# A change to a kernel

A Trainium2 kernel in Tile. Each change is traced through the code before it is run; then its result is given, and at the end why.

## The inputs

From the reference program:

~~~python
D_MODEL = 1024
BATCH = 1
SEQ = 512
DEPTH = 2
DEC_BATCH = 8
DEC_SEQ = 8
PAST_LEN = 4096
PAGE_SIZE = 128
MIX_W = D_MODEL
ATTN_W = MIX_W // 2
HEAD_DIM = 64
N_HEADS = ATTN_W // HEAD_DIM
N_KV_HEADS = 2
GROUP = N_HEADS // N_KV_HEADS
KV_W = N_KV_HEADS * HEAD_DIM
LRU_W = MIX_W - ATTN_W
N_LRU_BLOCKS = 8
LRU_BLOCK = LRU_W // N_LRU_BLOCKS
CONV_WIDTH = 4
RG_C = 8.0
WINDOW = 128
Q_BLOCK = 128
D_FF = ((8 * D_MODEL // 3 + 127) // 128) * 128
N_MOD = 9
FFN_RES = 0.5
IN_COLS = ATTN_W + 2 * KV_W + 2 * LRU_W
SPLITS = (ATTN_W, ATTN_W + KV_W, ATTN_W + 2 * KV_W, ATTN_W + 2 * KV_W + LRU_W)
RMS_EPS = 1e-6
NEG_INF = -1e30
kernel_name = 'hymba_rglru_swa_sink_alibi_macaron_adaln_step'
_drawn_inputs = setup_inputs
def setup_inputs(seed: int = 0) -> dict:
    key = jax.random.key(seed)
    ks = list(jax.random.split(key, 40))
    def nrm(shape, scale):
        return jax.random.normal(ks.pop(), shape, jnp.float32) * scale
    u = jax.random.uniform(ks.pop(), (DEPTH, LRU_W), jnp.float32, minval=0.9, maxval=0.999)
    a_base = u ** (1.0 / RG_C)
    lru_lambda = jnp.log(a_base) - jnp.log1p(-a_base)
    return {
        'x_prompt': nrm((BATCH, SEQ, D_MODEL), 1.0),
        'x_sample': nrm((DEC_BATCH, DEC_SEQ, D_MODEL), 1.0),
        'cache_k': nrm((DEPTH, DEC_BATCH, WINDOW, N_KV_HEADS, HEAD_DIM), 1.0),
        'cache_v': nrm((DEPTH, DEC_BATCH, WINDOW, N_KV_HEADS, HEAD_DIM), 1.0),
        'state_conv': nrm((DEPTH, DEC_BATCH, CONV_WIDTH - 1, LRU_W), 1.0),
        'state_lru': nrm((DEPTH, DEC_BATCH, LRU_W), 0.5),
        'c_prompt': nrm((BATCH, D_MODEL), 1.0),
        'c_sample': nrm((DEC_BATCH, D_MODEL), 1.0),
        'w_ada': nrm((DEPTH, D_MODEL, N_MOD * D_MODEL), 0.02),
        'b_ada': nrm((DEPTH, N_MOD * D_MODEL), 0.02),
        'w1_gate': nrm((DEPTH, D_MODEL, D_FF), D_MODEL ** -0.5),
        'w1_up': nrm((DEPTH, D_MODEL, D_FF), D_MODEL ** -0.5),
        'w1_down': nrm((DEPTH, D_FF, D_MODEL), D_FF ** -0.5),
        'w_in': nrm((DEPTH, D_MODEL, IN_COLS), D_MODEL ** -0.5),
        'q_gain': 1.0 + nrm((DEPTH, HEAD_DIM), 0.05),
        'k_gain': 1.0 + nrm((DEPTH, HEAD_DIM), 0.05),
        'sinks': nrm((DEPTH, N_HEADS), 0.5),
        'conv_w': nrm((DEPTH, CONV_WIDTH, LRU_W), CONV_WIDTH ** -0.5),
        'conv_b': nrm((DEPTH, LRU_W), 0.02),
        'w_rg': nrm((DEPTH, N_LRU_BLOCKS, LRU_BLOCK, LRU_BLOCK), LRU_BLOCK ** -0.5),
        'b_rg': nrm((DEPTH, LRU_W), 0.02),
        'w_ig': nrm((DEPTH, N_LRU_BLOCKS, LRU_BLOCK, LRU_BLOCK), LRU_BLOCK ** -0.5),
        'b_ig': nrm((DEPTH, LRU_W), 0.02),
        'lru_lambda': lru_lambda,
        'beta_attn': 1.0 + nrm((DEPTH, ATTN_W), 0.05),
        'beta_lru': 1.0 + nrm((DEPTH, LRU_W), 0.05),
        'w_out': nrm((DEPTH, MIX_W, D_MODEL), MIX_W ** -0.5),
        'w2_gate': nrm((DEPTH, D_MODEL, D_FF), D_MODEL ** -0.5),
        'w2_up': nrm((DEPTH, D_MODEL, D_FF), D_MODEL ** -0.5),
        'w2_down': nrm((DEPTH, D_FF, D_MODEL), D_FF ** -0.5),
    }
def setup_inputs(seed=0):
    import zlib
    import numpy as np
    out = dict(_drawn_inputs(seed))
    spreads = {}
    factors = {'q_gain': 4.65,
     'b_rg': 8.0,
     'b_ig': 7.903,
     'beta_attn': 2.945,
     'beta_lru': 3.219,
     'sinks': 3.888}
    for name, (base, spread) in spreads.items():
        noise = np.random.default_rng([zlib.crc32(name.encode()), seed]).standard_normal(out[name].shape)
        drawn = base * np.exp(spread * noise) if base else spread * noise
        out[name] = __import__('jax').numpy.asarray(drawn.astype(out[name].dtype))
    for name, factor in factors.items():
        out[name] = (out[name] * factor).astype(out[name].dtype)
    return out
~~~

## The kernel

This version passes the check below. Parts that the changes do not touch are left out, as marked.

~~~python
from contextlib import ExitStack
import numpy as np
import concourse.bass as bass
import concourse.bacc as bacc
import concourse.tile as tile
from concourse import mybir
from concourse.bass_utils import run_bass_kernel_spmd
from concourse.masks import make_identity
F32 = mybir.dt.float32
F32R = mybir.dt.float32r
I32 = mybir.dt.int32
AF = mybir.ActivationFunctionType
ALU = mybir.AluOpType
AX = mybir.AxisListType
PSUM = bass.MemoryType.PSUM
P = 128
D = 1024
KT = D // P
SEQ = 512
DEPTH = 2
NB = 8
TS = 8
NS = NB * TS
NT = NS + SEQ
HALF = NT // 2
DFF = 2816
FT = DFF // P
GROUPS = ((4, 4, 4, 2, 4, 4), (2, 4, 4, 4, 4, 4))
NA = (1, 4)
START = 8
ADA0 = 3
PLAIN = ((2, 1), (1, 1))
LATE = (0, 0)
T3POOL = True
ADA_AT = (0, 3, 6, 9)
HD = 64
NH = 8
NKV = 2
G = 4
W = 128
LW = 512
LC = LW // P
QB = SEQ // W
CW = 4
EPS = 1e-6
NSEQ = 1 + NB
NEG = -1e33
MAGIC = 0x5F3759DF
SLOT = 608
STEPS = (1, 4)
PEND = ((1, 3), 0)
MA1 = (0, 2)
CF = (19, 2, 2, 1, 1, 2, 1, 1, 0, 3, 2, 0, 1, 1, 0, 0, 1, 0, 2, 1, 0, 0, 1, 1, 1, 1, 1, 0, 0, 1, 1, 0, 1, 1, 1, 0, 1, 0, 2, 0, 0, 3, 1, 0, 0, 1, 2, 0)
WCUT = (2, 2)
HEAD = 2
HOLDW = True
E1, E2, E3 = True, ((2, 4), (0, 2), (0, 1), ()), 6
GATE0 = 0
SCAN = 22
LAG = 2
ROWS = [NS] + [P] * QB
COLS = [0] + [NS + n * W for n in range(QB)]
POOLK = ((2, 5, 7), (6, 7), (1, 6))
ACCP = ((), (), ())
MERGEP = (0, 1, 2)
SMUL = (0, 1)
TURN = (0, 1)
ATC = (0, 0)
QMUL = (0, 1, 0, 1)
KVC = (0, 1)
GELU_C = 0.7978845608028654
GELU_A = (0.044715 * GELU_C) ** 0.5
R_CW, R_CB, R_BR, R_BI, R_LAM, R_BL, R_SL, R_SC, R_BA, R_QG = 0, 8, 10, 12, 14, 16, 18, 34, 82, 84
NR = 86
def slope(h):
    return 2.0 ** (-8.0 * (h + 1) / NH)
def dist_tables():
    i = np.arange(W)[:, None]
    j = np.arange(2 * W)[None, :]
    d = W + i - j
    prompt = np.where((d >= 0) & (d <= W), -d, NEG).astype(np.float32)
    rows = np.arange(P)
    b4, g, t = rows // 32, rows // 8 % 4, rows % 8
    sample = np.full((2, P, W + NS), NEG, np.float32)
    j = np.arange(W)[None, :]
    d = W + t[:, None] - j
    near = np.where(d <= W, -d, NEG)
    cb, cj = np.arange(NS) // TS, np.arange(NS) % TS
    slopes = np.zeros((P, NKV + G), np.float32)
    slopes[:, NKV:] = np.where(g[:, None] == np.arange(G), 0.0, NEG)
    for bq in range(2):
        sample[bq, :, :W] = near
        own = (cb[None, :] == (4 * bq + b4)[:, None]) & (cj[None, :] <= t[:, None])
        sample[bq, :, W:] = np.where(own, -(t[:, None] - cj[None, :]), NEG)
    for kv in range(NKV):
        slopes[:, kv] = [-slope(kv * G + x) for x in g]
    qscale = np.zeros((P, G), np.float32)
    for kv in range(NKV):
        for x in range(G):
            qscale[kv * HD:(kv + 1) * HD, x] = HD ** -0.5 / slope(kv * G + x)
    return prompt, sample, slopes, qscale
class Norm:
    def __init__(self, net, srcs, width, out, pooled=()):
        self.net, self.srcs, self.width, self.out, self.mm, self.pooled = net, srcs, width, out, net.mm, pooled
    def add(self, i, bank=None):
        net, nc = self.net, self.net.nc
        if i == 0:
            self.acc = net.t("acc", [P, HALF])
            nc.scalar.activation(self.acc, self.srcs[0], AF.Square)
            return
        sq = net.t("sq", [P, HALF]) if bank is None else bank[:, :HALF]
        nc.scalar.activation(sq, self.srcs[i], AF.Square)
        r = (nc.gpsimd if i in self.pooled else nc.vector).tensor_tensor(self.acc, self.acc, sq, ALU.add)
        return None if i in self.pooled else r
    def reduce(self):
        net, nc, q = self.net, self.net.nc, 96
        self.rep = net.ps("nrm")
        for c in range(3):
            self.mm(self.rep[:q, HALF + c:HALF + c + 1], self.acc[:, c * q:(c + 1) * q], net.ones[:, 0:1], start=True, stop=True)
        var = net.t("tiny", [P, 16])
        nc.vector.tensor_scalar(var[:q, :3], self.rep[:q, HALF:HALF + 3], 1.0 / self.width, EPS, ALU.mult, ALU.add)
        y = net.newton(var[:q, :3], (q, 3))
        self.dgs = []
        for c in range(3):
            dg = net.t("diag", [P, P])[:, :q]
            nc.scalar.mul(dg[:q, :], net.ident[:q, :q], y[:, c:c + 1])
            self.dgs.append(dg)
    def finish(self):
        net, q = self.net, 96
        for c, dg in enumerate(self.dgs):
            self.mm(self.rep[:, c * q:(c + 1) * q], net.ones[:q, :], dg[:q, :], start=True, stop=True)
        self.out(self.rep)
class Net:
    def __init__(self, tc, ctx, I, O):
        self.tc, self.nc, self.I, self.O = tc, tc.nc, I, O
        self.cp = ctx.enter_context(tc.tile_pool(name="cp", bufs=1))
        self.sp = ctx.enter_context(tc.tile_pool(name="sp", bufs=1))
        self.pp = ctx.enter_context(tc.tile_pool(name="pp", bufs=1, space=PSUM))
        self.n = self.adan = 0
        self.flip = 0
        self.last = self.room = self.tail = self.hold = self.parts = None
        self.done = {}
        self.now, self.cur, self.queue, self.ended = 0, None, [], []
    BUFS = {"t": 14, "u": 12, "P": 4, "pT": 3, "raw": 4, "wh": 4, "wl": 4, "hn": 4, "sq": 2, "acc": 2, "nt": 3, "mod": 2,
            "tiny": 8, "blk": 1, "diag": 3, "kv0": 1, "pack": 1, "sm": 16, "qs": 1}
    BANKS = {"mm": 3, "sc": 2, "tp": 1, "pv": 1, "nrm": 1}
    def t(self, tag, shape, dt=F32):
        self.n += 1
        return self.sp.tile(shape, dt, tag=tag, name=f"{tag}_{self.n}", bufs=self.BUFS[tag])
    def slot(self, shape, dt=F32, tag="t"):
        n = 1
        for s in shape[1:]:
            n *= s
        tl = self.t(tag, [P, {"t": SLOT, "u": NT}.get(tag, 512)], dt)
        v = tl[:shape[0], :n]
        if len(shape) == 3:
            v = v.rearrange("p (a b) -> p a b", b=shape[2])
        return v
    def ps(self, tag="mm"):
        self.n += 1
        return self.pp.tile([P, 512], F32, tag=tag, name=f"ps_{tag}_{self.n}", bufs=self.BANKS[tag])
    def const(self, name, shape, dt=F32):
        return self.cp.tile(shape, dt, name=name, tag=name)
    def order(self, first, second):
        self.tc.add_manual_dep(second.ins, first.ins.name, mybir.DependencyInfo(
            mybir.DependencyClass.NoSync, mybir.DependencyReason.DATA), reason="order")
    def pin(self, r):
        if self.last is not None:
            self.tc.add_manual_dep(r.ins, self.last, mybir.DependencyInfo(
                mybir.DependencyClass.NoSync, mybir.DependencyReason.DATA), reason="order")
        self.last = r.ins.name
        return r
    def mm(self, *a, **k):
        return self.pin(self.nc.tensor.matmul(*a, **k))
    def tr(self, *a, **k):
        return self.pin(self.nc.tensor.transpose(*a, **k))
    def copy(self, out, in_):
        self.flip ^= 1
        if self.flip:
            self.nc.vector.tensor_copy(out, in_)
        else:
            self.nc.scalar.copy(out, in_)
    def split(self, hi, lo, src, pool=False):
        a = self.nc.scalar.copy(hi, src)
        b = (self.nc.gpsimd if pool else self.nc.vector).tensor_tensor(lo, src, hi.bitcast(F32), ALU.subtract)
        if self.hold:
            self.order(self.hold[0], a)
            if not pool:
                self.order(self.hold[1], b)
        return a, b
    def mm3(self, out, ws, xs, pin=False, mid=None):
        n = len(ws)
        mm = self.mm if pin else self.nc.tensor.matmul
        for k, ((wh, wl), (xh, xl)) in enumerate(zip(ws, xs)):
            if mid and k == n // 2:
                mid()
            mm(out, wh, xh, start=(k == 0), stop=False)
            mm(out, wh, xl, start=False, stop=False)
            mm(out, wl, xh, start=False, stop=(k == n - 1))
    def prod(self, out, w, x, start, stop):
        self.mm(out, w[0], x[0], start=start, stop=False)
        self.mm(out, w[0], x[1], start=False, stop=False)
        self.mm(out, w[1], x[0], start=False, stop=stop)
    def open_w(self, srcs):
        ws = []
        for tag, src in zip("ttur", srcs):
            w = []
            if tag == "r":
                raw = self.t("raw", [P, 2, 2, 4, P], F32R)
            for kh in range(2):
                hi, lo = [raw[:, kh, i] if tag == "r" else self.slot([P, 4, P], F32R, tag) for i in range(2)]
                self.split(hi, lo, src[:, 4 * kh:4 * kh + 4, :], True)
                w += [(hi[:, k, :], lo[:, k, :]) for k in range(4)]
            ws.append(w)
        return ws
    def open_ffn(self, l, ws):
        raws = self.load_pair(l, ws, 0)
        return self.open_w([r[:, :, j * P:(j + 1) * P] for j in range(2) for r in raws])
    def open_mixer(self, l):
        raws = [self.win(l, 768 + ch * 256) for ch in range(2)]
        return self.open_w([r[:, :, j * P:(j + 1) * P] for r in raws for j in range(2)])
# ... lines 222 to 237 left out
        nc, I = self.nc, self.I
# ... lines 239 to 251 left out
        pst = self.ps("tp")
# ... lines 253 to 260 left out
        pb = self.ps("tp")
# ... lines 262 to 264 left out
    def first_load(self, l, q):
        out = []
        for s in range(2):
            c0 = s * D + q * 256
            pieces = []
            for k, n in [(0, KT)] if q in (0, 3) else [(k, 2) for k in range(0, KT, 2)]:
                raw = self.t("raw", [P, 2048]).rearrange("p (k c) -> p k c", c=256) if n == KT else \
                    self.slot([P, 2, 256], tag="tu"[s])
                self.nc.sync.dma_start(raw, self.I["w_ada"][l].rearrange("(k p) f -> p k f", p=P)[:, k:k + n, c0:c0 + 256])
                pieces += [raw[:, i, :] for i in range(n)]
            out.append(pieces)
        return out
    def ada_first(self, l, loads):
        nc = self.nc
        mod = self.mods[l]
        for q, raws in enumerate(loads):
# ... lines 281 to 289 left out
            tp = self.ps("tp")
            self.tr(tp[:, :P], ev[:, :P], self.ident)
            out = mod[:, :16, :].rearrange("p (a r) s -> p a r s", a=2)[:, :, 2 * q:2 * q + 2, :]
            nc.vector.tensor_tensor(
                out, tp[:, :P].rearrange("p (a r s) -> p a r s", a=2, s=32)[:, :, :, :NSEQ],
                self.badaT[:, l, :16].rearrange("p (a r) -> p a r", a=2)[:, :, 2 * q:2 * q + 2].unsqueeze(3)
                .to_broadcast([P, 2, 2, NSEQ]), ALU.add)
            sc = mod[:, 8 + 2 * q:10 + 2 * q, :]
            nc.vector.tensor_scalar(sc, sc, 1.0, None, ALU.add)
            yield
    def load_x(self):
        nc, I = self.nc, self.I
        self.xT = self.const("xT", [P, KT, NT])
        self.ss = self.t("tiny", [P, 16])[:, :5]
        nc.gpsimd.memset(self.ss, 1.0)
        for t in range(5):
            rows, col = (NS, 0) if t == 0 else (P, NS + (t - 1) * P)
            xr = self.t("wl", [P, D]) if t == 0 else self.t("hn", [P, 4, NT]).rearrange("p a b -> p (a b)")[:, :D]
            src = I["x_sample"].rearrange("b t d -> (b t) d") if t == 0 else I["x_prompt"][0, (t - 1) * P:t * P, :]
            nc.sync.dma_start(xr[:rows, :], src)
            sq = self.t("wh", [P, D])
            nc.scalar.activation(sq[:rows, :], xr[:rows, :], AF.Square, accum_out=self.ss[:rows, t:t + 1])
            for kh in range(2):
                pt = self.ps(("mm", "sc")[kh])
                for k in range(4):
                    self.tr(pt[:, k * P:k * P + rows], xr[:rows, (kh * 4 + k) * P:(kh * 4 + k + 1) * P],
                                        self.ident[:rows, :rows])
                self.copy(self.xT[:, kh * 4:kh * 4 + 4, col:col + rows],
                          pt.rearrange("p (k c) -> p k c", c=P)[:, :, :rows])
    def first_norm(self):
        nc = self.nc
        nc.vector.tensor_scalar(self.ss, self.ss, 1.0 / D, EPS, ALU.mult, ALU.add)
        y = self.newton(self.ss, (P, 5))
        reps = [self.ps(tag) for tag in ("tp", "nrm")]
        for t in range(5):
            r = ROWS[t]
            dg = self.t("diag", [P, P])
            if t % 2:
                nc.scalar.mul(dg[:r, :r], self.ident[:r, :r], y[:r, t:t + 1])
            else:
                nc.vector.tensor_scalar(dg[:r, :r], self.ident[:r, :r], y[:r, t:t + 1], None, ALU.mult)
            for h in range(2):
                c0, c1 = max(COLS[t], h * HALF), min(COLS[t] + r, (h + 1) * HALF)
                if c0 < c1:
                    self.mm(reps[h][:, c0 - h * HALF:c1 - h * HALF], self.ones[:r, :], dg[:r, c0 - COLS[t]:c1 - COLS[t]],
                            start=True, stop=True)
        self.reps = []
        for ps in reps:
            self.reps.append(self.t("sq", [P, HALF]))
            nc.scalar.copy(self.reps[-1], ps[:, :HALF])
    def params(self):
        nc, I = self.nc, self.I
        R = self.slot([P, SLOT])[:NR, :LW]
        nc.gpsimd.memset(R, 0.0)
        q = nc.sync
        for r, nm in ((R_CB, "conv_b"), (R_BR, "b_rg"), (R_BI, "b_ig"), (R_LAM, "lru_lambda"), (R_BL, "beta_lru")):
            q.dma_start(R[r:r + DEPTH, :], I[nm])
        q.dma_start(R[R_CW:R_CW + 8, :], I["conv_w"].rearrange("l t w -> (l t) w"))
        q.dma_start(R[R_SL:R_SL + 2 * NB, :], I["state_lru"].rearrange("l b w -> (l b) w"))
        q.dma_start(R[R_SC:R_SC + 6 * NB, :], I["state_conv"].rearrange("l b t w -> (l b t) w"))
        for kv in range(NKV):
            q.dma_start(R[R_BA:R_BA + DEPTH, :].rearrange("p (g k d) -> p g k d", k=NKV, d=HD)[:, :, kv, :],
                        I["beta_attn"].rearrange("p (k g d) -> p k g d", g=G, d=HD)[:, kv])
            q.dma_start(R[R_QG:R_QG + DEPTH, kv * HD:(kv + 1) * HD], I["q_gain"])
        self.PT = self.const("PT", [P, LC, NR])
        ptp = self.ps("tp")
        for c in range(LC):
            nc.tensor.transpose(ptp[:, c * NR:(c + 1) * NR], R[:, c * P:(c + 1) * P], self.ident[:NR, :NR])
        nc.vector.tensor_copy(self.PT, ptp[:, :LC * NR].rearrange("p (c r) -> p c r", r=NR))
        lam = self.PT[:, :, R_LAM:R_LAM + DEPTH]
        def c8(name):
            return self.const(name, [P, LC, DEPTH])
        y, s, s2, acc, mx = c8("sy"), c8("ss"), c8("ss2"), c8("sacc"), c8("smx")
        nc.vector.scalar_tensor_tensor(y, lam, -1.0, lam, ALU.mult, ALU.min)
        nc.scalar.activation(y, y, AF.Exp)
# ... lines 365 to 384 left out
        self.kg = self.const("kg", [P, DEPTH, HD])
# ... lines 386 to 408 left out
    def ada_steps(self, l, first=0):
# ... lines 410 to 413 left out
        for cg in range(first, 5):
# ... lines 415 to 428 left out
            tp = self.ps("tp")
# ... lines 430 to 432 left out
            nc.vector.tensor_tensor(
                mod[:, k0:k0 + kn, :].rearrange("p (j i) s -> p i j s", i=nt),
                tp[:, :nt * P].rearrange("p (i j s) -> p i j s", j=4, s=32)[:, :, :, :NSEQ],
                self.badaT[:, l, k0:k0 + kn].rearrange("p (j i) -> p i j", i=nt).unsqueeze(3).to_broadcast([P, nt, 4, NSEQ]),
                ALU.add)
            if cg in (0, 2, 3):
                a = mod[:, k0 + (0 if cg == 2 else 8):k0 + (8 if cg == 2 else 16), :]
                nc.vector.tensor_scalar(a, a, 1.0, None, ALU.add)
            else:
                a = mod[:, k0:k0 + 8, :]
                nc.vector.tensor_scalar(a, a, 0.5, None, ALU.mult)
            yield
    def ada(self, n):
        for _ in range(n):
            if next(self.adaq, "end") == "end":
                return
            self.adan += 1
    def newton(self, var, shape):
        nc = self.nc
        y = self.t("tiny", [P, 16])
        t = self.t("tiny", [P, 16])
        r, c = shape
        y, t = y[:r, :c], t[:r, :c]
        nc.vector.tensor_scalar(t.bitcast(I32), var.bitcast(I32), 1, None, ALU.logical_shift_right)
        nc.vector.tensor_scalar(y.bitcast(I32), t.bitcast(I32), -1, MAGIC, ALU.mult, ALU.add)
        for _ in range(3):
            nc.vector.tensor_tensor(t, y, y, ALU.mult)
            nc.vector.scalar_tensor_tensor(t, t, -0.5, var, ALU.mult, ALU.mult)
            nc.vector.scalar_tensor_tensor(y, t, 1.5, y, ALU.add, ALU.mult)
        return y
    def new_hn(self):
        hi = [self.t("hn", [P, 4, NT], F32R) for _ in range(2)]
        lo = [self.t("hn", [P, 4, NT], F32R) for _ in range(2)]
        return hi, lo
    def modulate(self, hn, h, mod, s0, rep, kb=4, ks=range(KT), pooled=(), banks=None):
        nc = self.nc
        hi, lo = hn
        c0 = h * HALF
        p0 = NS if h == 0 else 0
        turn = [0]
        def mid(k=None):
            if banks is None or k in pooled:
                return self.t("nt", [P, HALF])
            turn[0] += 1
            return self.ps(banks[turn[0] % len(banks)])[:, :HALF]
        for k in ks:
            if h == 0 and k % kb == 0:
                t = mid()[:, :kb * NS].rearrange("p (k c) -> p k c", c=NS)
                nc.vector.tensor_tensor(t, self.xT[:, k:k + kb, :NS], rep[:, :NS].unsqueeze(1).to_broadcast([P, kb, NS]), ALU.mult)
                t4 = t.rearrange("p k (b i) -> p k b i", i=TS)
                for base, op in ((s0 + 8, ALU.mult), (s0, ALU.add)):
                    nc.vector.tensor_tensor(t4, t4, mod[:, base + k:base + k + kb, 1:].unsqueeze(3).to_broadcast([P, kb, NB, TS]), op)
                kk = k % 4
                self.split(hi[k // 4][:, kk:kk + kb, :NS], lo[k // 4][:, kk:kk + kb, :NS], t)
# ... lines 487 to 498 left out
    def xparts(self, hn, c0, n):
        return [(hn[0][k // 4][:, k % 4, c0:c0 + n], hn[1][k // 4][:, k % 4, c0:c0 + n]) for k in range(KT)]
    def update(self, m, h, ps, mod, g0):
        nc = self.nc
        c0 = h * HALF
        p0 = NS if h == 0 else 0
        if h == 0:
            tmp = ps[:, :NS].rearrange("p (b i) -> p b i", i=TS)
            nc.vector.tensor_tensor(tmp, tmp, mod[:, g0 + m, 1:].unsqueeze(2).to_broadcast([P, NB, TS]), ALU.mult)
            xs = self.xT[:, m, :NS].rearrange("p (b i) -> p b i", i=TS)
            nc.vector.tensor_tensor(xs, xs, tmp, ALU.add)
        xp = self.xT[:, m, c0 + p0:c0 + HALF]
        self.done[m, h] = ps
        self.upd = nc.vector.scalar_tensor_tensor(xp, ps[:, p0:HALF], mod[:, g0 + m, 0:1], xp, ALU.mult, ALU.add)
    def wsplit(self, src, shape, pool=False):
        hi = self.t("wh", [P, 1024], F32R)
        lo = self.t("wl", [P, 1024], F32R)
        a, b = shape
        hi = hi[:, :a * b].rearrange("p (a b) -> p a b", b=b)
        lo = lo[:, :a * b].rearrange("p (a b) -> p a b", b=b)
        n = WCUT[bool(pool)]
        for i in range(n):
            p = slice(i * a // n, (i + 1) * a // n)
            self.split(hi[:, p], lo[:, p], src[:, p], pool)
        return hi, lo
    def load_pair(self, l, ws, f0):
        raws = []
        for w in ws:
            raw = self.t("raw", [P, 2048]).rearrange("p (k c) -> p k c", c=256)
            self.nc.sync.dma_start(raw, self.I[w][l].rearrange("(k p) f -> p k f", p=P)[:, :, f0 * P:(f0 + 2) * P])
            raws.append(raw)
        return raws
    def ffn(self, l, ws, wd, s0, hn, pend, nxt, groups, ada_n, wo=None, open_next=None, start=None, raws=None, after=None):
        nc, I = self.nc, self.I
# ... lines 533 to 549 left out
                def act(j, h, pg, pu):
                    st = self.slot([P, HALF], tag="pT")
                    nc.scalar.activation(st, pg[:, :HALF], AF.Silu)
                    nc.vector.tensor_tensor(st, st, pu[:, :HALF], ALU.mult)
                    hh, hl = hts[j]
                    self.split(hh[:, h * HALF:(h + 1) * HALF], hl[:, h * HALF:(h + 1) * HALF], st)
# ... lines 556 to 569 left out
                    def done(b, h, ps):
                        if b % 2:
                            act(b // 2, h, pg[0], ps)
                        else:
                            pg[0] = ps
# ... lines 575 to 577 left out
                    def products(ps, j, wi, h, ks):
                        whi, wlo = wt[wi][j]
                        for k in ks:
                            for n, (w, x) in enumerate(((whi, 0), (whi, 1), (wlo, 0))):
                                self.mm(ps[:, :HALF], w[:, k, :], xs[h][k][x], start=k + n == 0, stop=k == KT - 1 and n == 2)
# ... lines 583 to 605 left out
            def head():
                for m, h in ((0, 0), (1, 0), (2, 0), (3, 0)) if halves else ((0, 0), (0, 1), (1, 0), (1, 1)):
                    heads.append(self.ps(("mm", "sc")[len(heads) % 2]))
                    self.down_part(heads[-1], h, units[m], hid, nf, slice(0, nf - 2), pin)
                self.end_pair()
            def down(m, h, tag):
                ps = heads.pop(0) if heads else None
                self.down_part(ps or self.ps(tag), h, units[m], hid, nf, slice(nf - 2 if ps else 0, nf), pin, (m, mod, g0))
# ... lines 614 to 642 left out
    def sums(self, hn):
        nc = self.nc
        def blk(kh, h):
            return [(hn[0][kh][:, k, h * HALF:(h + 1) * HALF], hn[1][kh][:, k, h * HALF:(h + 1) * HALF]) for k in range(4)]
        def new(hi, lo):
            hs, ls = [[self.slot([P, 2, HALF], F32R, tag) for _ in range(2)] for tag in (hi, lo)]
            return [(hs[k // 2][:, k % 2, :], ls[k // 2][:, k % 2, :]) for k in range(4)]
        b11, b12, b21, b22 = blk(0, 0), blk(0, 1), blk(1, 0), blk(1, 1)
        t1, t2, t4 = new("u", "u"), new("u", "t"), new("t", "t")
        def tt(eng, o, a, b, op):
            eng.tensor_tensor(o, *[x.bitcast(F32) if x.dtype == F32R else x for x in (a, b)], op)
# ... lines 654 to 669 left out
        for k in range(4):
# ... lines 671 to 674 left out
            self.split(*b12[k], a, T3POOL)
    def part(self, src):
        if self.room is None:
            self.room = self.t("wh", [P, 1024], F32R), self.t("wl", [P, 1024], F32R)
            w = [x[:, :512] for x in self.room]
        else:
            w = [x[:, 512:] for x in self.room]
            self.room = None
        hi, lo = [x.rearrange("p (k c) -> p k c", c=P) for x in w]
        self.split(hi, lo, src)
        return hi, lo
    def pair(self, raws, bs, hts, ada_n, late):
        gate = [self.slot([P, NT]) for _ in range(2)]
        up = [self.slot([P, NT], tag="u") for _ in range(2)]
        orders = ((1, 2, 3, 7, 6, 5, 4), (1, 2, 7, 6, 5, 3, 4)) if late else ((1, 7, 6, 2, 5, 3, 4),) * 2
        quads = [self.quad(orders[0], raws[0], bs, gate), self.quad(orders[1], raws[1], bs, up, gate, hts)]
        for n, q in enumerate((0, 0, 0, 1, 1, 0, 0, 0, 0, 1, 1, 1, 1) if late else (0, 0, 0, 0, 0, 0, 1, 0, 1, 1, 1, 1, 1)):
            next(quads[q])
            if n == 0:
                self.end_pair()
            if n in ADA_AT:
                self.ada(ada_n // len(ADA_AT) + (ADA_AT.index(n) < ada_n % len(ADA_AT)))
        self.tail = quads[1]
    def end_pair(self):
        if self.tail:
            next(self.tail)
            self.tail = None
# ... lines 702 to 704 left out
        def prod(ps, a, b, start):
            for k in range(4):
                for n, (x, y) in enumerate(((0, 0), (0, 1), (1, 0))):
                    nc.tensor.matmul(ps[:, :HALF], a[x][:, k, :], b[k][y], start=start and k + n == 0, stop=k == 3 and n == 2,
                                     skip_group_check=True)
# ... lines 710 to 717 left out
        def add(c, a, b):
            nc.vector.tensor_tensor(c, a, b, ALU.add)
# ... lines 720 to 762 left out
    def steps(self, nxt, m, h):
        last = (m - 1, h) if m else (KT - 1, 0)
        r = nxt[last[1]].add(last[0], self.done.pop(last)) if m or h else None
        if r:
            self.order(self.upd, r)
        if h and m == STEPS[0]:
            nxt[0].reduce()
        if h and m == STEPS[1]:
            nxt[0].finish()
    def down_part(self, ps, h, u, hid, nf, fs, pin=False, up=None):
        hs = slice(h * HALF, (h + 1) * HALF)
        mm = self.mm if pin else self.nc.tensor.matmul
        for f in range(nf)[fs]:
            for n, (x, y) in enumerate(((0, 0), (0, 1), (1, 0))):
                mm(ps[:, :HALF], u[x][:, f, :], hid[f][y][:, hs], start=f + n == 0, stop=f == nf - 1 and n == 2)
        if up:
            self.update(up[0], h, ps, *up[1:])
    def down(self, m, h, u, hid, nf, mod, g0, tag="mm", pin=False):
        self.down_part(self.ps(tag), h, u, hid, nf, slice(0, nf), pin, (m, mod, g0))
    def win(self, l, c0):
        raw = self.t("raw", [P, 2048]).rearrange("p (k c) -> p k c", c=256)
        self.nc.sync.dma_start(raw, self.I["w_in"][l].rearrange("(k p) f -> p k f", p=P)[:, :, c0:c0 + 256])
        return raw
    def layer_loads(self, l):
        nc, I, O = self.nc, self.I, self.O
        self.blk = blk = self.t("blk", [P, LC, 2, P])
        nc.gpsimd.memset(blk, 0.0)
        for gi, nm in enumerate(("w_rg", "w_ig")):
            for par in range(2):
                nc.sync.dma_start(blk[par * 64:par * 64 + 64, :, gi, par * 64:par * 64 + 64],
                                  I[nm][l].rearrange("(c two) i o -> two i c o", two=2)[par])
        for nm, o in (("cache_k", O[6]), ("cache_v", O[7])):
            nc.sync.dma_start(o[l, :, :W - TS], I[nm][l, :, TS:])
    def mixer(self, l, mod, hn, pend, nxt, wo, open_next):
        nc, I, O = self.nc, self.I, self.O
        PT = self.PT
# ... lines 799 to 807 left out
        def done(c, h, ps):
            xp = xps[c]
            if h == 0:
                nc.scalar.copy(xp[:, :88].rearrange("p (b t) -> p b t", t=11)[:, :, 3:],
                               ps[:, :NS].rearrange("p (b t) -> p b t", t=TS))
                nc.scalar.copy(xp[:, 91:91 + HALF - NS], ps[:, NS:HALF])
                return
            nc.scalar.copy(xp[:, 91 + HALF - NS:603], ps[:, :HALF])
            nc.gpsimd.tensor_copy(pack[:, c, :24].rearrange("p (b t) -> p b t", t=3),
                                  xp[:, :88].rearrange("p (b t) -> p b t", t=11)[:, :, 8:])
            nc.gpsimd.tensor_copy(pack[:, c, 24:27], xp[:, 600:603])
            xcs.append(self.lru_conv(l, c, xp))
        self.opening(wo, xs, ("mm", "sc") * 2, pend, done)
        st = {"l": l, "mod": mod, "hn": hn, "xs": xs, "pack": pack, "xcs": xcs, "nxt": nxt, "open_next": open_next}
        fill = self.stream(st)
        def f(n=1):
            for _ in range(n):
                self.tick()
                next(fill, None)
# ... lines 827 to 829 left out
        for n, nm in enumerate(("cache_k", "cache_v")):
            nc.sync.dma_start(caches[:, n], I[nm][l].rearrange("b w k d -> w b (k d)"))
        kT = st["kT"] = self.slot([P, NT], tag="u")
        qT = [self.slot([P, NT], tag="u") for _ in range(G)]
        qs = self.t("qs", [P, 256])
        def keys(t):
            r = ROWS[t]
            tp = self.ps("tp")
            self.tr(tp[:, :r], st["kt"][t][:r, :], self.ident[:r, :r])
            nc.scalar.copy(kT[:, COLS[t]:COLS[t] + r], tp[:, :r])
        def queries(t):
            r = ROWS[t]
            tp = self.ps("tp")
            for g in range(G):
                self.tr(tp[:, g * P:g * P + r], st["qtok"][t][:r, g * P:(g + 1) * P], self.ident[:r, :r])
            for g in range(G):
                if t == 0:
                    o = qs.rearrange("p (b g i) -> p g b i", g=G, i=TS)[:, g]
                    i = tp[:, g * P:g * P + r].rearrange("p (b i) -> p b i", i=TS)
                else:
                    o, i = qT[g][:, COLS[t]:COLS[t] + r], tp[:, g * P:g * P + r]
                if t and QMUL[g]:
                    nc.vector.tensor_scalar(o, i, self.qg[:, l, g:g + 1], None, ALU.mult)
                else:
                    nc.scalar.mul(o, i, self.qg[:, l, g:g + 1])
        def cache_keys(bq):
            tp = self.ps("tp")
            for b in range(4):
                self.tr(tp[:, b * P:(b + 1) * P], caches[:, 0, bq * 4 + b, :], self.ident)
            st["ckT"] = self.slot([P, 4, P], tag="pT")
            nc.scalar.copy(st["ckT"], tp.rearrange("p (b c) -> p b c", c=P))
        na = [self.merge(qT, h, [PT[:, g, R_BA + l:R_BA + l + 1] for g in range(G)], st.setdefault("al", [])) for h in range(2)]
        st["na"], st["at"] = na, qT
        def squares(h):
            if h == 0:
                st["al"] += [(self.slot([P, NT], F32R, "u"), self.slot([P, NT], F32R)) for _ in range(G)]
            for g in range(G):
                na[h].add(g)
            self.submit(na[h], NA[h])
# ... lines 869 to 891 left out
    def pack_out(self, l, pack):
        nc, O = self.nc, self.O
        tp = self.ps("tp")
        for c in range(LC):
            self.tr(tp[:36, c * P:(c + 1) * P], pack[:, c, :], self.ident)
        st = self.slot([36, 512], tag="pT")
        nc.vector.tensor_copy(st, tp[:36, :])
        nc.sync.dma_start(O[8][l].rearrange("b t w -> (b t) w"), st[:24, :])
        nc.sync.dma_start(O[4][l, 0], st[24:27, :])
        nc.sync.dma_start(O[9][l], st[27:35, :])
        nc.sync.dma_start(O[5][l], st[35:36, :])
    def stream(self, st):
        nc, I, O, PT = self.nc, self.I, self.O, self.PT
        l, mod, hn, xs = st["l"], st["mod"], st["hn"], st["xs"]
        def cols(ch):
            raw = self.win(l, ch * 256)
            return [self.wsplit(raw[:, 4 * kh:4 * kh + 4, :], (4, 256), True) for kh in range(2)]
        def tile(w, t, out):
            ps = self.ps()
            xt = self.xparts(hn, COLS[t], P)
            for k in range(KT):
                if k == 4:
                    yield
                wh, wl = w[k // 4]
                for n, (a, b) in enumerate(((xt[k][0], wh), (xt[k][1], wh), (xt[k][0], wl))):
                    self.mm(ps[:, :256], a, b[:, k % 4, :], start=(k + n == 0), stop=(k == KT - 1 and n == 2))
            out(ps, t, ROWS[t])
            yield
        st["kt"], st["vt"], st["qtok"] = [], [], {}
        ss = self.t("tiny", [P, 16])
        nc.gpsimd.memset(ss, 1.0)
        def kv(ps, t, r):
            if t == 0:
                c = self.t("kv0", [P, 2, P])
                kt, vt = c[:, 0, :], c[:, 1, :]
            else:
                if t == 1:
                    st["kv"] = [self.slot([P, 4, P], tag="u") for _ in range(2)]
                kt, vt = [x[:, t - 1, :] for x in st["kv"]]
            st["vt"].append(vt)
            st["kt"].append(kt)
            (nc.vector.tensor_copy if KVC[0] else nc.scalar.copy)(kt[:r, :], ps[:r, :P])
            (nc.vector.tensor_copy if KVC[1] else nc.scalar.copy)(vt[:r, :], ps[:r, P:256])
            self.row_sums(kt[:r, :], r, NKV, ss[:r, 2 * t:2 * t + 2])
            if t < 4:
                return
            nc.vector.tensor_scalar(ss[:, :10], ss[:, :10], 1.0 / HD, EPS, ALU.mult, ALU.add)
            y = self.newton(ss[:, :10], (P, 10))
            for t in range(5):
                r = ROWS[t]
                for h in range(NKV):
                    k = st["kt"][t][:r, h * HD:(h + 1) * HD]
                    nc.vector.scalar_tensor_tensor(k, k, y[:r, 2 * t + h:2 * t + h + 1], self.kg[:r, l, :], ALU.mult, ALU.mult)
            for t, o in ((0, O[6:8]), (4, O[2:4])):
                for dst, src in zip(o, (st["kt"][t], st["vt"][t])):
                    dst = dst[l, :, W - TS:].rearrange("b t k d -> b t (k d)") if t == 0 else dst[l, 0].rearrange("t k d -> t (k d)")
                    nc.sync.dma_start(dst, src[:ROWS[t], :])
        def q(ch):
            def out(ps, t, r):
                if ch == 0:
                    st["qtok"][t] = self.slot([P, 512], tag="u")
                qt = st["qtok"][t][:r, :]
                nc.scalar.copy(qt.rearrange("p (g k d) -> p g k d", k=NKV, d=HD)[:, :, ch, :],
                               ps[:r, :256].rearrange("p (g d) -> p g d", d=HD))
                if ch:
                    sm = self.t("tiny", [P, 16])[:r, :NH]
                    self.row_sums(qt, r, NH, sm)
                    nc.vector.tensor_scalar(sm, sm, 1.0 / HD, EPS, ALU.mult, ALU.add)
                    y = self.newton(sm, (r, NH))
                    q3 = qt.rearrange("p (h d) -> p h d", d=HD)
                    nc.vector.tensor_tensor(q3, q3, y.unsqueeze(2).to_broadcast([r, NH, HD]), ALU.mult)
            return out
        self.avs = []
        gates = iter([g for c in range(LC) for g in (self.lru_gates(l, c, st["xcs"][c]),) * 2])
        wkv, wq0 = cols(2), cols(0)
        wq1 = cols(1)
        order = [(wkv, t, kv) for t in range(5)]
        order += [(w, t, q(c)) for c, w, t in ((0, wq0, 0), (0, wq0, 1), (1, wq1, 0), (1, wq1, 1), (0, wq0, 2), (0, wq0, 3),
                                               (0, wq0, 4), (1, wq1, 2), (1, wq1, 3), (1, wq1, 4))]
        n = 0
        for w, t, out in order:
# ... lines 973 to 979 left out
            if n == SCAN:
                hss = self.lru_scan(l, self.avs)
                for c in range(LC):
                    nc.gpsimd.tensor_copy(st["pack"][:, c, 27:35], hss[c][:, 7:NS:TS])
                    nc.gpsimd.tensor_copy(st["pack"][:, c, 35:36], hss[c][:, NT - 1:NT])
        wts = []
        for ch in range(2):
# ... lines 987 to 993 left out
        def units(raw, mp):
            w = self.wsplit(raw[:, :, mp * 256:(mp + 1) * 256], (LC, 256), True)
            return [[x[:, :, j * P:(j + 1) * P] for x in w] for j in range(2)]
        ml = [(self.slot([P, NT], F32R), self.slot([P, NT], F32R)) for _ in range(LC)]
        nl = [self.merge(hss, h, [PT[:, c, R_BL + l:R_BL + l + 1] for c in range(LC)], ml) for h in range(2)]
        lru = []
        for h in range(2):
            hs = slice(h * HALF, (h + 1) * HALF)
            for c in range(LC):
                ps = self.ps()
                wt = wts[c]
                for k in range(KT):
                    if k == 4:
                        yield
                    self.prod(ps[:, :HALF], (wt[0][:, k, :], wt[1][:, k, :]), xs[h][k], k == 0, k == KT - 1)
                g = ps[:, :HALF]
                t = self.t("nt", [P, HALF])
                nc.scalar.activation(t, g, AF.Square, scale=GELU_A)
                nc.vector.scalar_tensor_tensor(t, t, GELU_C, g, ALU.add, ALU.mult)
                nc.scalar.activation(t, t, AF.Tanh)
                nc.vector.scalar_tensor_tensor(t, t, 1.0, g, ALU.add, ALU.mult)
                nc.vector.scalar_tensor_tensor(hss[c][:, hs], t, 0.5, hss[c][:, hs], ALU.mult, ALU.mult)
                nl[h].add(c)
                if h:
                    lru += units(raws[c // 2], c % 2)
                yield
            self.submit(nl[h])
        raws = []
        for u in range(2):
            raw = self.t("raw", [P, 2048]).rearrange("p (k c) -> p k c", c=512)
            for kv in range(NKV):
                nc.sync.dma_start(raw[kv * HD:(kv + 1) * HD],
                                  I["w_out"][l, kv * 256:(kv + 1) * 256, u * 512:(u + 1) * 512].rearrange("(g d) n -> d g n", d=HD))
            raws.append(raw)
        attn = []
        for h in range(2):
            self.flush(nl[h])
            for m in range(KT):
                self.down(m, h, lru[m], ml, LC, mod, 40, pin=True)
                if h and m % 2:
                    attn += units(raws[m // 4], m // 2 % 2)
# ... lines 1035 to 1043 left out
    def submit(self, norm, delay=2):
        self.queue.append((norm, self.now + delay))
    def tick(self):
        self.now += 1
        if self.cur:
            if self.now >= self.cur[1] + LAG:
                self.cur[0].finish()
                self.ended.append(self.cur[0])
                self.cur = None
        elif self.queue and self.queue[0][1] <= self.now:
            n = self.queue.pop(0)[0]
            n.reduce()
            self.cur = (n, self.now)
    def flush(self, norm):
        while norm not in self.ended:
            assert self.cur or self.queue
            self.tick()
    def row_sums(self, x, rows, nh, out):
        nc = self.nc
        sq = self.slot([P, 512], tag="P")[:rows, :nh * HD]
        nc.scalar.activation(sq, x, AF.Square)
        nc.vector.tensor_reduce(out, sq.rearrange("p (h d) -> p h d", d=HD), AX.X, ALU.add)
    def merge(self, srcs, h, betas, parts):
        nc = self.nc
        hs = slice(h * HALF, (h + 1) * HALF)
        def out(rep):
            for i, (s, b, (hi, lo)) in enumerate(zip(srcs, betas, parts)):
                t = self.t("nt", [P, HALF])
                nc.vector.scalar_tensor_tensor(t, s[:, hs], b, rep[:, :HALF], ALU.mult, ALU.mult)
                self.split(hi[:, hs], lo[:, hs], t, i in MERGEP)
        return Norm(self, [s[:, hs] for s in srcs], 512, out)
    def soft(self, l, rows_ps, pts, nd, scales, sinks, nh):
        nc = self.nc
        nm, es, dn = [self.t("sm", [P, 8])[:, :nh] for _ in range(3)]
        for i, (ps, p) in enumerate(zip(rows_ps, pts)):
# ... lines 1079 to 1086 left out
        for i, p in enumerate(pts):
            if SMUL[i]:
                nc.scalar.mul(p, p, dn[:, i:i + 1])
            else:
                nc.vector.tensor_scalar(p, p, dn[:, i:i + 1], None, ALU.mult)
    def prompt_chain(self, l, n, gp, qT, kT, vts, at):
        nc = self.nc
        nk = 1 if n == 0 else 2
# ... lines 1095 to 1103 left out
        for kv in range(NKV):
# ... lines 1105 to 1107 left out
        pTs = []
        def turn(kt):
            tp = self.ps("tp")
            for g in range(G):
                self.tr(tp[:, g * W:(g + 1) * W], pts[g][:, kt * W:(kt + 1) * W], self.ident)
            pTs.append(self.slot([P, 512], tag="pT"))
            if TURN[kt]:
                nc.vector.tensor_copy(pTs[-1], tp)
            else:
                nc.scalar.copy(pTs[-1], tp)
# ... lines 1118 to 1122 left out
        for kt in range(nk):
# ... lines 1124 to 1130 left out
    def sample_chain(self, l, bq, kv, qs, kT, st, caches, at):
        nc = self.nc
        NK = W + NS
        pr = slice(kv * HD, (kv + 1) * HD)
        ckT, vt = st["ckT"], st["vt"][0]
# ... lines 1136 to 1143 left out
        tp = self.ps("tp")
# ... lines 1145 to 1160 left out
        def col(r):
            return self.PT[:, c, r:r + 1]
# ... lines 1163 to 1167 left out
        def v3(a):
            return a.rearrange("p (b t) -> p b t", t=11)
# ... lines 1170 to 1173 left out
    def lru_gates(self, l, c, xc):
# ... lines 1175 to 1185 left out
        T = xc
# ... lines 1187 to 1195 left out
    def lru_scan(self, l, avs):
        nc = self.nc
        prev = self.lastexp
        for a, v, g in avs:
            r = nc.scalar.activation(v, v, AF.Sqrt, scale=0.25)
            self.tc.add_manual_dep(r.ins, prev, mybir.DependencyInfo(
                mybir.DependencyClass.NoSync, mybir.DependencyReason.DATA), reason="order")
            prev = r.ins.name
        hss = []
# ... lines 1205 to 1218 left out
        st = {}
        def one(m, h):
            if m % 4 == 0:
                st["ps"] = [self.ps(tag) for tag in ("tp", "pv", "nrm")]
                st["row"] = [self.slot([P, 512], tag="P") for _ in range(3)]
            for (c0, n, dst), ps, row in zip(pieces[h], st["ps"], st["row"]):
                nc.tensor.transpose(ps[:n, (m % 4) * P:(m % 4 + 1) * P], self.xT[:, m, c0:c0 + n], self.ident)
                if m % 4 == 3:
                    self.copy(row[:n, :], ps[:n, :])
                    nc.sync.dma_start(dst[:, (m - 3) * P:(m + 1) * P], row[:n, :])
        def after(m, h):
            if "last" in st:
                one(*st.pop("last"))
            st["last"] = (m, h)
            if h == 1 and m == KT - 1:
                one(m, h)
        return after
    def run(self):
# ... lines 1237 to 1253 left out
        def opened():
            for q in range(4):
                for h in range(2):
                    self.modulate(hn, h, self.mods[0], 0, self.reps[h], 2, range(2 * q, 2 * q + 2))
                yield q
        self.adaq = self.ada_steps(0, 1)
        box = {}
        def into(l, s0):
            def norm(h):
                def out(rep):
                    if h == 0:
                        box["hn"] = self.new_hn()
                    self.modulate(box["hn"], h, self.mods[l], s0, rep, pooled=POOLK[s0 // 24], banks=("tp", "pv"))
                return Norm(self, [self.xT[:, k, h * HALF:(h + 1) * HALF] for k in range(KT)], D, out, ACCP[s0 // 24])
            return [norm(h) for h in range(2)]
        def start(l):
            if l == 0:
                self.params()
            self.layer_loads(l)
# ... lines 1273 to 1288 left out
INS = ["x_prompt", "x_sample", "cache_k", "cache_v", "state_conv", "state_lru", "c_prompt", "c_sample",
# ... lines 1290 to 1292 left out
KV = (NKV, HD)
OUTS = [(1, SEQ, D), (NB, TS, D), (DEPTH, 1, W) + KV, (DEPTH, 1, W) + KV, (DEPTH, 1, CW - 1, LW), (DEPTH, 1, LW),
        (DEPTH, NB, W) + KV, (DEPTH, NB, W) + KV, (DEPTH, NB, CW - 1, LW), (DEPTH, NB, LW)]
def kernel(**inputs):
# ... lines 1297 to 1300 left out
    for name, a in items:
        arrays[f"in_{name}_dram"] = a
        aps[name] = nc.dram_tensor(f"in_{name}_dram", a.shape, mybir.dt.from_np(a.dtype), kind="ExternalInput").ap()
    outs = [nc.dram_tensor(f"out_{i}_dram", s, F32, kind="ExternalOutput").ap() for i, s in enumerate(OUTS)]
# ... lines 1305 to 1309 left out
~~~

## The check

Each version is built for the chip and then run in the instruction-level simulator with its race detector on. The run must end, and the outputs must be finite and agree with the reference within bounds. A version can fail by a data race, a semaphore race, a deadlock, NaN or inf, wrong values, a read of memory that it has not written, or a refusal by the build. The simulator fills memory that was never written with NaN and refuses most reads of bytes that still belong to an earlier tile. Tile gives a tile its slot at its first write; tiles of one tag take their slots in the order in which the code first writes them, while other ready work may be reordered; a deadlock over slots is found when the kernel is built.

## Change 1, to the kernel above

~~~diff
--- before.py
+++ after.py
@@ -60,7 +60,7 @@
 LAG = 2
 ROWS = [NS] + [P] * QB
 COLS = [0] + [NS + n * W for n in range(QB)]
-POOLK = ((2, 5, 7), (6, 7), (1, 6))
+POOLK = ((1, 3, 5, 7),) * 3
 ACCP = ((), (), ())
 MERGEP = (0, 1, 2)
 SMUL = (0, 1)
@@ -70,8 +70,8 @@
 KVC = (0, 1)
 GELU_C = 0.7978845608028654
 GELU_A = (0.044715 * GELU_C) ** 0.5
-R_CW, R_CB, R_BR, R_BI, R_LAM, R_BL, R_SL, R_SC, R_BA, R_QG = 0, 8, 10, 12, 14, 16, 18, 34, 82, 84
-NR = 86
+R_CW, R_CB, R_BR, R_BI, R_LAM, R_BL, R_SL, R_SC, R_BA, R_QG, R_KG = 0, 8, 10, 12, 14, 16, 18, 34, 82, 84, 86
+NR = 88
 def slope(h):
     return 2.0 ** (-8.0 * (h + 1) / NH)
 def dist_tables():
@@ -117,9 +117,7 @@
         self.rep = net.ps("nrm")
         for c in range(3):
             self.mm(self.rep[:q, HALF + c:HALF + c + 1], self.acc[:, c * q:(c + 1) * q], net.ones[:, 0:1], start=True, stop=True)
-        var = net.t("tiny", [P, 16])
-        nc.vector.tensor_scalar(var[:q, :3], self.rep[:q, HALF:HALF + 3], 1.0 / self.width, EPS, ALU.mult, ALU.add)
-        y = net.newton(var[:q, :3], (q, 3))
+        y = net.newton(self.rep[:q, HALF:HALF + 3], self.width, (q, 3), self.rep[:, HALF + 4:])
         self.dgs = []
         for c in range(3):
             dg = net.t("diag", [P, P])[:, :q]
@@ -318,9 +316,8 @@
                           pt.rearrange("p (k c) -> p k c", c=P)[:, :, :rows])
     def first_norm(self):
         nc = self.nc
-        nc.vector.tensor_scalar(self.ss, self.ss, 1.0 / D, EPS, ALU.mult, ALU.add)
-        y = self.newton(self.ss, (P, 5))
         reps = [self.ps(tag) for tag in ("tp", "nrm")]
+        y = self.newton(self.ss, D, (P, 5), reps[1][:, HALF:])
         for t in range(5):
             r = ROWS[t]
             dg = self.t("diag", [P, P])
@@ -351,6 +348,7 @@
             q.dma_start(R[R_BA:R_BA + DEPTH, :].rearrange("p (g k d) -> p g k d", k=NKV, d=HD)[:, :, kv, :],
                         I["beta_attn"].rearrange("p (k g d) -> p k g d", g=G, d=HD)[:, kv])
             q.dma_start(R[R_QG:R_QG + DEPTH, kv * HD:(kv + 1) * HD], I["q_gain"])
+            q.dma_start(R[R_KG:R_KG + DEPTH, kv * HD:(kv + 1) * HD], I["k_gain"])
         self.PT = self.const("PT", [P, LC, NR])
         ptp = self.ps("tp")
         for c in range(LC):
@@ -447,19 +445,20 @@
             if next(self.adaq, "end") == "end":
                 return
             self.adan += 1
-    def newton(self, var, shape):
-        nc = self.nc
-        y = self.t("tiny", [P, 16])
-        t = self.t("tiny", [P, 16])
+    def newton(self, src, width, shape, bank, keep=False):
+        nc = self.nc
         r, c = shape
-        y, t = y[:r, :c], t[:r, :c]
-        nc.vector.tensor_scalar(t.bitcast(I32), var.bitcast(I32), 1, None, ALU.logical_shift_right)
-        nc.vector.tensor_scalar(y.bitcast(I32), t.bitcast(I32), -1, MAGIC, ALU.mult, ALU.add)
-        for _ in range(3):
-            nc.vector.tensor_tensor(t, y, y, ALU.mult)
-            nc.vector.scalar_tensor_tensor(t, t, -0.5, var, ALU.mult, ALU.mult)
-            nc.vector.scalar_tensor_tensor(y, t, 1.5, y, ALU.add, ALU.mult)
-        return y
+        y = bank[:r, :c]
+        var, t = [self.t("tiny", [P, 16])[:r, :c] for _ in range(2)]
+        out = y if keep else self.t("tiny", [P, 16])[:r, :c]
+        nc.vector.tensor_scalar(var, src, 1.0 / width, EPS, ALU.mult, ALU.add)
+        nc.vector.tensor_scalar(y.bitcast(I32), var.bitcast(I32), 1, None, ALU.logical_shift_right)
+        nc.vector.tensor_scalar(y.bitcast(I32), y.bitcast(I32), -1, MAGIC, ALU.mult, ALU.add)
+        for i in range(3):
+            nc.vector.tensor_tensor(t, y, var, ALU.mult)
+            nc.vector.scalar_tensor_tensor(t, t, -0.5, y, ALU.mult, ALU.mult)
+            nc.vector.scalar_tensor_tensor(out if i == 2 else y, t, 1.5, y, ALU.add, ALU.mult)
+        return out
     def new_hn(self):
         hi = [self.t("hn", [P, 4, NT], F32R) for _ in range(2)]
         lo = [self.t("hn", [P, 4, NT], F32R) for _ in range(2)]
@@ -836,7 +835,7 @@
             r = ROWS[t]
             tp = self.ps("tp")
             self.tr(tp[:, :r], st["kt"][t][:r, :], self.ident[:r, :r])
-            nc.scalar.copy(kT[:, COLS[t]:COLS[t] + r], tp[:, :r])
+            nc.scalar.mul(kT[:, COLS[t]:COLS[t] + r], tp[:, :r], PT[:, 0, R_KG + l:R_KG + l + 1])
         def queries(t):
             r = ROWS[t]
             tp = self.ps("tp")
@@ -935,15 +934,15 @@
             self.row_sums(kt[:r, :], r, NKV, ss[:r, 2 * t:2 * t + 2])
             if t < 4:
                 return
-            nc.vector.tensor_scalar(ss[:, :10], ss[:, :10], 1.0 / HD, EPS, ALU.mult, ALU.add)
-            y = self.newton(ss[:, :10], (P, 10))
+            y = self.newton(ss[:, :10], HD, (P, 10), ps[:, 256:], True)
             for t in range(5):
-                r = ROWS[t]
-                for h in range(NKV):
-                    k = st["kt"][t][:r, h * HD:(h + 1) * HD]
-                    nc.vector.scalar_tensor_tensor(k, k, y[:r, 2 * t + h:2 * t + h + 1], self.kg[:r, l, :], ALU.mult, ALU.mult)
+                k = st["kt"][t][:ROWS[t], :].rearrange("p (k d) -> p k d", d=HD)
+                nc.vector.tensor_tensor(k, k, y[:ROWS[t], 2 * t:2 * t + 2].unsqueeze(2).to_broadcast([ROWS[t], NKV, HD]), ALU.mult)
             for t, o in ((0, O[6:8]), (4, O[2:4])):
-                for dst, src in zip(o, (st["kt"][t], st["vt"][t])):
+                kout = self.t("diag", [P, P])
+                nc.gpsimd.tensor_tensor(kout.rearrange("p (k d) -> p k d", d=HD), st["kt"][t].rearrange("p (k d) -> p k d", d=HD),
+                                        self.kg[:, l:l + 1, :].to_broadcast([P, NKV, HD]), ALU.mult)
+                for dst, src in zip(o, (kout, st["vt"][t])):
                     dst = dst[l, :, W - TS:].rearrange("b t k d -> b t (k d)") if t == 0 else dst[l, 0].rearrange("t k d -> t (k d)")
                     nc.sync.dma_start(dst, src[:ROWS[t], :])
         def q(ch):
@@ -956,8 +955,7 @@
                 if ch:
                     sm = self.t("tiny", [P, 16])[:r, :NH]
                     self.row_sums(qt, r, NH, sm)
-                    nc.vector.tensor_scalar(sm, sm, 1.0 / HD, EPS, ALU.mult, ALU.add)
-                    y = self.newton(sm, (r, NH))
+                    y = self.newton(sm, HD, (r, NH), ps[:, 256:], True)
                     q3 = qt.rearrange("p (h d) -> p h d", d=HD)
                     nc.vector.tensor_tensor(q3, q3, y.unsqueeze(2).to_broadcast([r, NH, HD]), ALU.mult)
             return out
@@ -1011,9 +1009,9 @@
                 nc.scalar.activation(t, g, AF.Square, scale=GELU_A)
                 nc.vector.scalar_tensor_tensor(t, t, GELU_C, g, ALU.add, ALU.mult)
                 nc.scalar.activation(t, t, AF.Tanh)
-                nc.vector.scalar_tensor_tensor(t, t, 1.0, g, ALU.add, ALU.mult)
-                nc.vector.scalar_tensor_tensor(hss[c][:, hs], t, 0.5, hss[c][:, hs], ALU.mult, ALU.mult)
-                nl[h].add(c)
+                nc.vector.scalar_tensor_tensor(g, t, 1.0, g, ALU.add, ALU.mult)
+                nc.vector.scalar_tensor_tensor(hss[c][:, hs], g, 0.5, hss[c][:, hs], ALU.mult, ALU.mult)
+                nl[h].add(c, ps)
                 if h:
                     lru += units(raws[c // 2], c % 2)
                 yield
~~~

### Trace

1. The diff, hunk by hunk.
 - `POOLK`: pooled set (1,3,5,7) for all three norms; decides which `modulate` temporaries are SBUF "nt" or PSUM "tp"/"pv".
 - `R_KG = 86`, `NR = 88`: two more rows of `R`, and columns of `PT`.
 - `Norm.reduce`: `newton` reads `rep[:96, 288:291]`, scratch at `rep[:, 292:]`, bank "nrm".
 - `first_norm`: scratch at `reps[1][:, 288:]`, bank "nrm".
 - `params`: DMA of `k_gain` into rows 86 and 87.
 - `newton`: `y` in PSUM, `var`, `t`, and `out` in "tiny".
 - `keys`: copy becomes a scaled copy by `PT[:, 0, R_KG + l]`.
 - `kv`: normalisation by `y` in the "mm" bank; new `kout` tiles of tag "diag", made on GpSimd.
 - `q`: `newton` with scratch `ps[:, 256:]`, kept in PSUM.
 - GELU: last temporary goes back to `g` in PSUM; the squares go to `ps`.

2. `POOLK`. `mid(k)` returns `self.t("nt", ...)` if `banks is None` or for `k in pooled`, and PSUM otherwise. Could GpSimd be handed a PSUM operand? In the printed h=0 sample part, `mid()` has k None, so `t` may be PSUM, and the following `self.split(..., t)` has no pool argument: ScalarE and VectorE read it. The per-k lines of `modulate` are partly left out and are not guessed at.

3. `R` and `PT`. `R` is `[P, SLOT]` cut to 88 rows, 512 columns, memset to 0 before the DMAs. Transposes write `ptp[:, c * 88:(c + 1) * 88]`, ending at column 352 of 512. The `k_gain` row is written at columns 0..63 and 64..127, so chunk c=0 places `k_gain[d]` on partition `kv * 64 + d`, which is the row order of `kT`. The index 86 + l is 86 or 87, inside 88. The scaled copy in `keys` therefore multiplies each row by its own gain.

4. `newton`, operands. `tensor_scalar(var, src, ...)`: in `reduce`, `src` is PSUM and `var` SBUF. `tensor_scalar(y.bitcast(I32), var.bitcast(I32), 1, ...)` writes a 4-byte dtype to PSUM, legal for VectorE. The next reads and writes `y` in place. Then `t = y * var` has one PSUM input, `t = t * -0.5 * y` one, and `(t + 1.5) * y` one. The Trainium skill (PSUM page) says that a VectorE instruction given two PSUM tensor inputs reads the second as zeros; no line here has two. Algebra: t = y·var·(-0.5)·y, y' = (t+1.5)·y, the same iteration as before. On trip i=2 the result goes to `out`; trips 0 and 1 go to `y`.

5. `newton`, scratch width and bank. In `reduce`, columns 292..294 follow the sums at 288..290. The later `finish` matmuls start with `start=True` over columns 0..287; that clears written bits for the whole bank, but no open sum lies there, and the diagonals read `out` in SBUF. In `first_norm`, columns 288..292 are used and matmuls fill below 288. `self.ss` had the memset to 1.0, so its unwritten rows stay finite. In `kv` and `q`, products occupy columns 0..255 and `y` starts at 256; `keep=True` holds that bank until the multiplies have read it. Same-bank use by two engines is ordered by Tile within the tile.

6. "tiny" count. `reduce`: var, y, t before; var, t, out now: three. `q`: sm, y, t before; sm, var, t now: three. `kv`: ss plus two either way. Eight slots hold the same pressure.

7. `kv` multiply. Trip t=0: `k = st["kt"][0][:64, :]`, `y[:64, 0:2]` broadcast to [64, 2, 64]; trip t=4: 128 rows, `y[:128, 8:10]`. One PSUM input. All rows of y exist, since `ss` was memset to 1.0 in full. The gain removed here reappears in `keys` and in `kout`; cached keys take no gain in `cache_keys`, so values are consistent.

8. `kout`. The instruction is `nc.gpsimd.tensor_tensor(kout..., st["kt"][t]..., self.kg[:, l:l + 1, :]...)`, with no row slice: all 128 partitions. Who wrote all 128 partitions of `st["kt"][0]`? For t=0, `c = self.t("kv0", [P, 2, P])` and `kt = c[:, 0, :]`, a fresh tile. Its only writers are `copy(kt[:r, :], ps[:r, :P])` with `r = ROWS[0] = NS = 64`, and the in-place multiply on `[:ROWS[t]]`, again 64 rows. Partitions 64..127 have no memset and no copy. The matmul did compute 128 PSUM rows, but only 64 were carried over.

9. Is that read harmless because the DMA sends `src[:ROWS[t], :]`? The output DMA does drop rows 64..127, so no output carries them. But the GpSimd instruction itself still reads them. "kv0" has one slot of its own tag, and its tile in the first mixer is the first owner, so no earlier `kv0` data lies there. The simulator has NaN in those bytes, and the read happens on every schedule. The old code multiplied only `[:r]` rows with `self.kg[:r, l, :]`, so this access is new. For t=4, r is 128 and the read is fully written. The finding stands: an operand half of which was never written.

10. "diag" slots. `kout` takes two of three "diag" slots, released by output DMAs. No matmul reads `kout`, so the PE chain does not wait on it directly. A norm whose three diagonals sit between `reduce` and `finish` could delay it; the driving lines in `mixer` and `stream` are partly left out, so this stays a side question.

11. GELU. `scalar_tensor_tensor(g, t, 1.0, g, ...)` has one PSUM input and writes fp32 PSUM; the next reads `g` and SBUF `hss`. `nl[h].add(c, ps)` for c=0 ignores the bank; for c=1..3 ScalarE writes squares over `ps[:, :288]` after VectorE has read `g`, an order that Tile's tracking of the tile supplies. `pooled` is empty in `merge`, so VectorE, not GpSimd, reads that bank.

12. Weighing. The PSUM moves, gains and counts close on the printed lines. The certain fault on every schedule is the first `kout` with t=0, in the first mixer: GpSimd reads partitions 64..127 of `kv0`, which nothing wrote. The forecast is a refusal for that unwritten read; if reported by its content, the same access would show as NaN on the way.

Verdict before the run: it reads memory that it has not written, or goes out of bounds (chance of passing: 5 in 100).

### Result

The version read memory that it had not written, or went out of bounds.

~~~text
RuntimeError: Attempt to read data for sbuf tensor kv0_838_5933 (id: 629) accessed memory that's partially uninitialized
~~~

## Trying a fix

Steps 8 and 9 found this fault: the partially uninitialized tensor `kv0_838_5933` (id 629) is the `kv0` tile that `kout`'s multiply reads at t=0. Slicing all three operands to `ROWS[t]`, 64 there, cures it; the DMA needs no other rows.

~~~diff
--- before.py
+++ after.py
@@ -940,7 +940,9 @@
                 nc.vector.tensor_tensor(k, k, y[:ROWS[t], 2 * t:2 * t + 2].unsqueeze(2).to_broadcast([ROWS[t], NKV, HD]), ALU.mult)
             for t, o in ((0, O[6:8]), (4, O[2:4])):
+                r = ROWS[t]
                 kout = self.t("diag", [P, P])
-                nc.gpsimd.tensor_tensor(kout.rearrange("p (k d) -> p k d", d=HD), st["kt"][t].rearrange("p (k d) -> p k d", d=HD),
-                                        self.kg[:, l:l + 1, :].to_broadcast([P, NKV, HD]), ALU.mult)
+                nc.gpsimd.tensor_tensor(kout[:r, :].rearrange("p (k d) -> p k d", d=HD),
+                                        st["kt"][t][:r, :].rearrange("p (k d) -> p k d", d=HD),
+                                        self.kg[:r, l:l + 1, :].to_broadcast([r, NKV, HD]), ALU.mult)
                 for dst, src in zip(o, (kout, st["vt"][t])):
                     dst = dst[l, :, W - TS:].rearrange("b t k d -> b t (k d)") if t == 0 else dst[l, 0].rearrange("t k d -> t (k d)")
~~~

At t=0 GpSimd now reads only the 64 rows that the copy and the in-place multiply wrote; at t=4 all 128 rows stay covered. The output DMA sends the same rows. The patch adds no tile. What the first fault may have hidden is in the left-out lines of `modulate`; the printed lines give no sign of a failure there. Chance of passing: 88 in 100.

The patched version passed the check.

The run confirms that the row slices end the refused read and that no other fault shows in the simulator; the patched version was not run on a chip. The patch cures the fault: it adds no ordering and gives up no part of the change or any overlap. The pass covers the version as a whole, so the pooled sets and the PSUM scratch are not proven one by one.

## Why change 1 failed

The rule comes from the check: a read of unwritten bytes by an instruction like this GpSimd `tensor_tensor` is refused, whether or not the result is used. Before the change, `k = st["kt"][t][:r, h * HD:(h + 1) * HD]` and `self.kg[:r, l, :]` kept the gain multiply within the written rows.

On a chip the extra rows would be multiplied partition by partition into rows 64 to 127 of `kout`, and by the code no output carries them: only the checker objects (not run).

The trace in hindsight. The forecast before the first run was right. Steps 8 and 9 decided it. Step 6 counts `reduce`, `q` and `kv` rightly, but its conclusion "Eight slots hold the same pressure" is false for `first_norm`, which it omits: ss, y, t before and ss, var, t, out now, four against three, still under eight. Step 10's doubt about `kout` in "diag" rested on left-out lines; the patched version keeps those two "diag" tiles and passes, which settles it for the check. The PSUM scratch, gain rows and GELU changes also stand in the patched version.

To carry over. When a per-row operation is rewritten over a whole tile, compare its partition count with the rows that the writers together have filled in the shortest case, here 64 of 128, even if the later DMA drops the extra rows.
